# A change to a kernel

A Trainium2 kernel in Tile for eight cores. Each change is traced through the code before it is run; then its result is given, and at the end why.

## The inputs

From the reference program:

~~~python
D_MODEL = 1024
BATCH = 1
SEQ = 256
DEPTH = 2
HEAD_DIM = 64
Q_BLOCK = 128
A_HEADS = 4
A_QK = A_HEADS * 2 * HEAD_DIM
A_V = A_HEADS * 2 * HEAD_DIM
B_HEADS = 8
B_W = B_HEADS * HEAD_DIM
GRID_W = 64
NA_ROWS_MAX = 8
NA_COLS = 16
C_HEADS = 8
C_W = C_HEADS * HEAD_DIM
C_CONFIGS = ((128, 1), (512, 4), (2048, 16))
T5_BUCKETS = 32
T5_MAX_DIST = 1024
T5_HEADS = A_HEADS + C_HEADS
D_FF = 2816
N_BRANCH = 3
IN_SPLITS = [A_QK, A_QK, A_V, B_W, B_W, B_W, C_W, C_W, C_W]
IN_COLS = sum(IN_SPLITS) + N_BRANCH * D_MODEL
EPS = 1e-6
kernel_name = "hybrid_gated_diff_na_dilated_encoder"
_drawn_inputs = setup_float32
def setup_float32(seed: int = 0) -> dict:
    key = jax.random.key(0)
    ks = jax.random.split(key, 26)
    nrm = lambda k, shape, s: jax.random.normal(k, shape, jnp.float32) * s
    gain = lambda k, shape: 1.0 + 0.05 * jax.random.normal(k, shape, jnp.float32)
    D = D_MODEL
    return {
        "x": nrm(ks[0], (BATCH, SEQ, D), 1.0),
        "g_ff1": gain(ks[1], (DEPTH, D)),
        "w1_ff1": nrm(ks[2], (DEPTH, D, D_FF), D ** -0.5),
        "w3_ff1": nrm(ks[3], (DEPTH, D, D_FF), D ** -0.5),
        "w2_ff1": nrm(ks[4], (DEPTH, D_FF, D), D_FF ** -0.5),
        "g_mix": gain(ks[5], (DEPTH, D)),
        "w_in": nrm(ks[6], (DEPTH, D, IN_COLS), D ** -0.5),
        "lam_q1": nrm(ks[7], (DEPTH, HEAD_DIM), 0.1),
        "lam_k1": nrm(ks[8], (DEPTH, HEAD_DIM), 0.1),
        "lam_q2": nrm(ks[9], (DEPTH, HEAD_DIM), 0.1),
        "lam_k2": nrm(ks[10], (DEPTH, HEAD_DIM), 0.1),
        "subln_g": gain(ks[11], (DEPTH, 2 * HEAD_DIM)),
        "na_rpb": nrm(ks[12], (DEPTH, B_HEADS, 2 * NA_ROWS_MAX - 1, 2 * NA_COLS - 1), 0.5),
        "t5_table": nrm(ks[13], (T5_BUCKETS, T5_HEADS), 0.5),
        "w_br_a": nrm(ks[14], (DEPTH, A_V, D), A_V ** -0.5),
        "w_br_b": nrm(ks[15], (DEPTH, B_W, D), B_W ** -0.5),
        "w_br_c": nrm(ks[16], (DEPTH, C_W, D), C_W ** -0.5),
        "w_o": nrm(ks[17], (DEPTH, D, D), D ** -0.5),
        "g_ff2": gain(ks[18], (DEPTH, D)),
        "w1_ff2": nrm(ks[19], (DEPTH, D, D_FF), D ** -0.5),
        "w3_ff2": nrm(ks[20], (DEPTH, D, D_FF), D ** -0.5),
        "w2_ff2": nrm(ks[21], (DEPTH, D_FF, D), D_FF ** -0.5),
        "g_final": gain(ks[22], (D,)),
    }
def setup_float32(seed=0):
    import zlib
    import numpy as np
    out = dict(_drawn_inputs(seed))
    spreads = {}
    factors = {'lam_q2': 5.341}
    for name, (base, spread) in spreads.items():
        noise = np.random.default_rng([zlib.crc32(name.encode()), seed]).standard_normal(out[name].shape)
        drawn = base * np.exp(spread * noise) if base else spread * noise
        out[name] = __import__('jax').numpy.asarray(drawn.astype(out[name].dtype))
    for name, factor in factors.items():
        out[name] = (out[name] * factor).astype(out[name].dtype)
    return out
def setup_inputs():
    return {k: jnp.asarray(v).astype(jnp.bfloat16) for k, v in setup_float32(0).items()}
~~~

## The kernel

This version passes the check below.

~~~python
import math
from contextlib import ExitStack
import ml_dtypes
import numpy as np
import concourse.bass as bass
from concourse import mybir
BF = mybir.dt.bfloat16
F32 = mybir.dt.float32
I32 = mybir.dt.int32
ALU = mybir.AluOpType
ACT = mybir.ActivationFunctionType
AX = mybir.AxisListType
GROUPS = [list(range(8))]
NEG = -1.0e30
EPS = 1e-6
MAGIC = 1597463007
C2, C1, C0 = (float(c) for c in np.polyfit(*(lambda t: (t, t ** -0.5))(1.0 + 0.0715 * np.cos((np.arange(64) + 0.5) * np.pi / 64)), 2))
CORES = ("core_a", "core_b", "hbm")
def input_shard_spec():
    cols = (None, None, CORES)
    return {
        "w1_ff1": cols, "w3_ff1": cols, "w2_ff1": (None, CORES, None),
        "w1_ff2": cols, "w3_ff2": cols,
        "w_o": cols, "w_br_a": cols, "w_br_b": cols, "w_br_c": cols,
        "g_mix": (None, CORES), "g_ff2": (None, CORES), "g_final": (CORES,),
    }
def t5_buckets(rel):
    rel = np.asarray(rel)
    n = np.abs(rel)
    nf = np.maximum(n, 1).astype(np.float32)
    large = 8 + (np.log(nf / np.float32(8)) / np.float32(math.log(1024 / 8)) * np.float32(8)).astype(np.int32)
    large = np.minimum(large, 15)
    return np.where(rel > 0, 16, 0) + np.where(n < 8, n, large)
def constants():
    parts, at = [], {}
    def put(name, a):
        full = np.zeros((128, a.shape[1]), np.float32)
        full[: a.shape[0]] = a
        at[name] = (sum(p.shape[1] for p in parts), a.shape[1])
        parts.append(full)
    eye = np.eye(128, dtype=np.float32)
    put("eye", eye)
    put("flip", eye[::-1])
    e64 = np.eye(64, dtype=np.float32)
    put("flip2", np.concatenate([e64[::-1], e64[::-1]], 1))
    put("eye2", np.concatenate([e64, e64], 0))
    c = 63 - np.arange(128) % 64
    start = np.clip(c - 8, 0, 48)
    kc = np.arange(64)
    ok = (kc[None] >= start[:, None]) & (kc[None] < start[:, None] + 16)
    put("keep", ok.astype(np.float32))
    put("drop", np.where(ok, 0.0, NEG).astype(np.float32))
    rel = np.arange(512) - 255
    mult = (np.abs(rel) <= 64) * 1 + (rel % 4 == 0) * 1 + (rel % 16 == 0) * 1
    logc = np.where(mult > 0, np.log(np.maximum(mult, 1)), NEG).astype(np.float32)
    hi = logc.astype(ml_dtypes.bfloat16).astype(np.float32)
    hot = (t5_buckets(rel)[None] == np.arange(32)[:, None]).astype(np.float32)
    hot = np.concatenate([hot, hi[None], (logc - hi)[None]], 0)
    return np.concatenate(parts, 1).astype(ml_dtypes.bfloat16), at, hot.astype(ml_dtypes.bfloat16)
def kernel(tc, ins, outs):
    nc = tc.nc
    out = outs[0]
    V, S, T = nc.vector, nc.scalar, nc.tensor
    table, at, hot_np = constants()
    table_d = nc.inline_tensor(table, name="ctab")
    hot_d = nc.inline_tensor(hot_np, name="chot")
    with ExitStack() as st:
        wp = st.enter_context(tc.sbuf_pool(name="weights", bufs=1))
        ap = st.enter_context(tc.sbuf_pool(name="acts", bufs=1))
        rp = st.enter_context(tc.sbuf_pool(name="rot", bufs=2))
        r1 = st.enter_context(tc.sbuf_pool(name="half", bufs=1))
        pm = st.enter_context(tc.psum_pool(name="pm", bufs=3))
        py = st.enter_context(tc.psum_pool(name="py", bufs=2))
        px = st.enter_context(tc.psum_pool(name="px", bufs=3))
        dp = st.enter_context(tc.tile_pool(name="dram", bufs=1, space=bass.MemoryType.DRAM))
        st.enter_context(tc.manual_schedule())
        pidv = nc.vector.partition_id()
        def bank(pool=pm, tag="mm"):
            return pool.tile([128, 512], F32, name=tag)
        grow = ap.tile([1, 1024], BF, name="grow")
        S.dma_start(out=grow[:], in_=ins["g_ff1"][0:1, :])
        ctab = ap.tile([128, table.shape[1]], BF, name="ctab")
        eye = ap.tile([128, 128], BF, name="eye")
        S.dma_start(out=eye[:], in_=table_d[:, 0:128])
        hot = ap.tile([34, 512], BF, name="hot")
        S.dma_start(out=hot[:], in_=hot_d[:, :])
        tab2 = ap.tile([34, 2], BF, name="tab2")
        V.memset(tab2[:, 0:1], 0.0)
        V.memset(tab2[:, 1:2], 1.0)
        x_nat = [r1.tile([128, 8, 128], BF, name=f"fo{t}")[:].rearrange("p k r -> p (k r)") for t in range(2)]
        def const(name, p=128):
            if name == "eye":
                return eye[0:p, :]
            o, n = at[name]
            return ctab[0:p, o:o + n]
        issued, queued, mm = [], [], [None]
        def load(dst, src):
            queued.append((dst, src))
        def pump(n, few=3, after=None):
            why = mybir.DependencyInfo(mybir.DependencyClass.Sync, mybir.DependencyReason.DATA)
            for _ in range(min(n, len(queued))):
                dst, src = queued.pop(0)
                i = nc.sync.dma_start(out=dst, in_=src)
                if few and len(issued) >= few:
                    tc.add_manual_dep(i.ins, issued[-few].ins.name, why, reason="few loads in flight")
                if after is not None:
                    tc.add_manual_dep(i.ins, after.ins.name, why, reason="the links are wanted before")
                    after = None
                issued.append(i)
        W = {}
        qa = ap.tile([128, 2, 128], BF, name="qa")
        qb = ap.tile([128, 2, 128], BF, name="qb")
        qc = ap.tile([128, 2, 128], BF, name="qc")
        vt = ap.tile([128, 2, 384], BF, name="vt")
        kt = ap.tile([128, 2, 256], BF, name="kt")
        wbc = [[wp.tile([128, 8, 128], BF, name=f"{z}{l}") for z in ("wb", "wc")] for l in range(2)]
        ones = ap.tile([128, 128], BF, name="ones")
        V.memset(ones[:], 1.0)
        for z in (qa[:], qb[:], qc[:], vt[:]):
            V.memset(z, 0.0)
        def load_ff(name, l, first=False):
            w1 = wp.tile([128, 8, 352], BF, name=f"w1_{name}{l}")
            w3 = wp.tile([128, 8, 352], BF, name=f"w3_{name}{l}")
            w2 = wp.tile([128, 3, 1024], BF, name=f"w2_{name}{l}")
            s1 = ins[f"w1_{name}"][l].rearrange("(k p) f -> p k f", p=128)
            s3 = ins[f"w3_{name}"][l].rearrange("(k p) f -> p k f", p=128)
            if first:
                load(x_nat[0], ins["x"][0, 0:128, :])
            for q in range(2):
                ks = slice(4 * q, 4 * q + 4)
                load(w1[:, ks, :], s1[:, ks, :])
                load(w3[:, ks, :], s3[:, ks, :])
            if first:
                load(x_nat[1], ins["x"][0, 128:256, :])
            if (name, l) == ("ff2", 1):
                s2 = ins["w2_ff2"][1, :, bass.ds(pid * 128, 128)].rearrange("(r q) d -> r q d", r=8)
                w2 = w2[:].rearrange("p c (r d) -> p c r d", r=8)
                for h in range(2):
                    rs = slice(4 * h, 4 * h + 4)
                    for c in range(2):
                        load(w2[:, c, rs, :], s2[rs, c:256:2, :].rearrange("r p d -> p r d"))
                load(w2[0:96, 2, :, :], s2[:, 256:352, :].rearrange("r p d -> p r d"))
            else:
                s2 = ins["w2_ff2"][l, bass.ds(pid * 352, 352), :] if name == "ff2" else ins["w2_ff1"][l]
                load(w2[:, 0:2, :], s2[0:256, :].rearrange("(p c) d -> p c d", p=128))
                load(w2[0:96, 2, :], s2[256:352, :])
            W[name, l] = (w1, w3, w2)
        def load_mix(l):
            w = wp.tile([128, 8, 1152], BF, name=f"win{l}")
            src = ins["w_in"][l].rearrange("(k p) c -> p k c", p=128)
            wv = w[:, :, 0:768].rearrange("p k (t c) -> p k t c", t=3)
            ha = pid // 2
            def halves(dst, s):
                for q in range(2):
                    load(dst[:, 4 * q:4 * q + 4], s[:, 4 * q:4 * q + 4])
            for t in (1, 0, 2):
                halves(wv[:, :, t, 0:128], src[:, :, bass.ds(ha * 128 + 512 * t, 128)])
                load(wv[:, :, t, 128:192], src[:, :, bass.ds(pid * 64 + 1536 + 512 * t, 64)])
                load(wv[:, :, t, 192:256], src[:, :, bass.ds(pid * 64 + 3072 + 512 * t, 64)])
            for n in range(3):
                halves(w[:, :, 768 + 128 * n:896 + 128 * n], src[:, :, bass.ds(pid * 128 + 4608 + 1024 * n, 128)])
            wa = wp.tile([128, 4, 128], BF, name=f"wa{l}")
            wb, wc = wbc[l]
            load(wb[0:64, :, :], ins["w_br_b"][l].rearrange("(h p) d -> p h d", p=64))
            load(wc[64:128, :, :], ins["w_br_c"][l].rearrange("(h p) d -> p h d", p=64))
            load(wa[:], ins["w_br_a"][l].rearrange("(h p) d -> p h d", p=128))
            wo = wp.tile([128, 8, 128], BF, name=f"wo{l}")
            halves(wo[:], ins["w_o"][l].rearrange("(r p) d -> p r d", p=128))
            W["mix", l] = (w, wa, wb, wc, wo)
        load_ff("ff1", 0, first=True)
        pump(8, 0)
        nc.sync.dma_start(out=ctab[:], in_=table_d[:, :])
        pid = nc.sync.partition_id()
        pidp = nc.gpsimd.partition_id()
        fhl = ap.tile([2, 2, 512], BF, name="fhl")
        fd = dp.tile([4, 512], BF, name="fd")
        x_own = ap.tile([128, 2, 128], BF, name="x_own")
        gown = ap.tile([128, 8], BF, name="gown")
        lam_in = ap.tile([128, 2, 4, 64], BF, name="lam_in")
        bias_b = ap.tile([128, 2, 2, 4, 64], BF, name="bias_b")
        bias_a = ap.tile([64, 2, 256], BF, name="bias_a")
        bias_c = ap.tile([128, 2, 2, 256], BF, name="bias_c")
        gfin = ap.tile([128, 128], BF, name="gfin")
        GI = {("mix", 0): 0, ("mix", 1): 1, ("ff2", 0): 2, ("ff2", 1): 3, ("ff1", 1): 4}
        small = nc.gpsimd.dma_start
        def own_loads():
            i = small(out=tab2[0:32, 0:1], in_=ins["t5_table"][:, bass.ds(pidp // 2, 1)])
            tc.add_manual_dep(i.ins, issued[3].ins.name, mybir.DependencyInfo(mybir.DependencyClass.Sync, mybir.DependencyReason.DATA), reason="the first weights go first")
            small(out=tab2[0:32, 1:2], in_=ins["t5_table"][:, bass.ds(pidp + 4, 1)])
            small(out=x_own[:], in_=ins["x"][0, :, bass.ds(pidp * 128, 128)].rearrange("(t p) d -> p t d", p=128))
            small(out=gown[:, 0:2], in_=ins["g_mix"][:, :].rearrange("l p -> p l"))
            small(out=gown[:, 4:5], in_=ins["g_ff1"][1, bass.ds(pidp * 128, 128)].unsqueeze(1))
            small(out=gown[:, 2:4], in_=ins["g_ff2"][:, :].rearrange("l p -> p l"))
            small(out=gown[:, 5:7], in_=ins["subln_g"][:, :].rearrange("l p -> p l"))
        def grid_bias_loads(half):
            rpb = ins["na_rpb"]
            for P in range(2):
                src = rpb[0].flatten()[bass.ds(pidp * 465 + (6 - 2 * half + P) * 31 - 48, 1)]
                for l in range(2):
                    small(out=bias_b[64 * P:64 * P + 64, l, half, :, :], in_=bass.AP(tensor=src.tensor, offset=src.offset + 3720 * l, ap=[[1, 64], [31, 4], [1, 64]]))
        def position_store():
            small(out=fd[:].rearrange("(a b) f -> a b f", a=2), in_=fhl[:])
        def bias_loads():
            src = fd[0:1, bass.ds((1 - pidp % 2) * 64, 256)]
            small(out=bias_a[:], in_=bass.AP(tensor=src.tensor, offset=src.offset, ap=[[1, 64], [128, 2], [1, 256]]))
            fda = fd[:]
            for b in range(2):
                small(out=bias_c[:, :, b, :], in_=bass.AP(tensor=fda.tensor, offset=fda.offset + (2 + b) * 512, ap=[[1, 128], [128, 2], [1, 256]]))
        def lambda_loads():
            for i, nm in enumerate(("lam_q1", "lam_k1", "lam_q2", "lam_k2")):
                small(out=lam_in[:, :, i, :], in_=ins[nm][:, :].partition_broadcast(128))
        def final_loads():
            nc.sync.dma_start(out=gfin[:], in_=ins["g_final"][:].partition_broadcast(128))
        def rsqrt_cols(v, rows=128):
            y = rp.tile([128, 1], F32, name="rs_y")[0:rows]
            t = rp.tile([128, 1], F32, name="rs_t")[0:rows]
            r = rp.tile([128, 1], F32, name="rs_r")[0:rows]
            V.tensor_scalar(y.bitcast(I32), v.bitcast(I32), -0.5, float(MAGIC), op0=ALU.mult, op1=ALU.add)
            V.tensor_scalar(t, y, v, y, op0=ALU.mult, op1=ALU.mult)
            V.tensor_scalar(r, t, C2, C1, op0=ALU.mult, op1=ALU.add)
            V.tensor_scalar(r, r, t, C0, op0=ALU.mult, op1=ALU.add)
            return y, r
        def mean_eps(total, n):
            v = rp.tile([128, 1], F32, name="rs_v")
            V.tensor_scalar(v[:], total, 1.0 / n, EPS, op0=ALU.mult, op1=ALU.add)
            return v[:]
        class Norm:
            pass
        def newton(nm, column=False):
            y, t = rsqrt_cols(nm.v)
            nm.dg = rp.tile([128, 128], BF, name="diag")
            V.tensor_scalar(nm.dg[:], const("eye"), y, t, op0=ALU.mult, op1=ALU.mult)
            if column:
                nm.rs = rp.tile([128, 1], F32, name="rs")
                V.tensor_tensor(nm.rs[:], y, t, op=ALU.mult)
        def spread(nm):
            bp = bank(px, "x")
            T.matmul(bp[:, 0:128], ones[:], nm.dg[:], start=True, stop=True)
            nm.bc = rp.tile([128, 128], F32, name="bc")
            S.copy(nm.bc[:], bp[:, 0:128])
        N = [Norm(), Norm()]
        gcol = ap.tile([128, 8], F32, name="gcol")
        junk = ap.tile([128, 1024], BF, name="junk")
        def first_gain():
            b = bank(px, "x")
            for k in range(8):
                T.matmul(b[:, k:k + 1], grow[0:1, 128 * k:128 * k + 128], ones[0:1, 0:1], start=k == 0, stop=k == 7)
            V.tensor_copy(gcol[:], b[:, 0:8])
        def zeros():
            for l in range(2):
                nc.gpsimd.memset(wbc[l][0][64:128, :, :], 0.0)
                nc.gpsimd.memset(wbc[l][1][0:64, :, :], 0.0)
        def first(t):
            h = rp.tile([128, 8, 128], BF, name=f"xall{t}")
            for q in range(2):
                b = bank(py, "y")
                for k in range(4):
                    T.matmul(b[:, 128 * k:128 * k + 128], x_nat[t][:, 512 * q + 128 * k:512 * q + 128 * k + 128], const("eye"), start=k == 0, stop=k == 3)
                if q:
                    for k in range(4):
                        S.activation(h[:, 4 + k, :], b[:, 128 * k:128 * k + 128], ACT.Copy, scale=gcol[:, 4 + k:5 + k])
                    continue
                V.tensor_tensor(h[:, 4 * q:4 * q + 4, :], b[:].rearrange("p (k r) -> p k r", k=4), gcol[:, 4 * q:4 * q + 4].unsqueeze(2).to_broadcast([128, 4, 128]), op=ALU.mult)
            N[t].x = h
        def first_stat(t):
            ssq = rp.tile([128, 1], F32, name="ssq")
            S.activation(junk[:], x_nat[t], ACT.Square, accum_out=ssq[:])
            N[t].v = mean_eps(ssq[:], 1024)
        def positions():
            fps = bank(px, "x")
            T.matmul(fps[0:2, :], tab2[:], hot[:], start=True, stop=True)
            V.tensor_copy(fhl[:, 0, :], fps[0:2, :])
            V.tensor_tensor(fhl[:, 1, :], fps[0:2, :], fhl[:, 0, :], op=ALU.subtract)
        load_mix(0)
        pump(3, 0)
        pump(9)
        own_loads()
        first_gain()
        first(0)
        first_stat(0)
        FC = (128, 128, 96)
        xres = [ap.tile([128, 128], F32, name=f"xres{t}") for t in range(2)]
        gvec = ap.tile([128, 8], F32, name="gvec")
        gsc = ap.tile([128, 5], F32, name="gsc")
        reye = {scale: ap.tile([128, 128], F32, name=f"reye{int(1 / scale)}") for scale in (0.25, 0.5)}
        def own_residual():
            V.tensor_copy(gvec[:, 0:7], gown[:, 0:7])
            for c0, n, scale in ((0, 2, 0.25), (2, 2, 0.5), (4, 1, 0.25)):
                V.tensor_scalar(gsc[:, c0:c0 + n], gown[:, c0:c0 + n], scale, None, op0=ALU.mult)
            for scale, e in reye.items():
                V.tensor_scalar(e[:], const("eye"), 1.0 / scale, None, op0=ALU.mult)
            b = bank(px, "x")
            for t in range(2):
                T.matmul(b[:, 128 * t:128 * t + 128], x_own[:, t, :], const("eye"), start=t == 0, stop=t == 1)
            for t in range(2):
                V.tensor_copy(xres[t][:], b[:, 128 * t:128 * t + 128])
        coef = ap.tile([128, 2], F32, name="coef")
        gsub = ap.tile([128, 2], F32, name="gsub")
        def tables():
            bb = bias_b[:].rearrange("p l h r k -> p (l h r) k")
            V.tensor_tensor(bb, bb, const("keep").unsqueeze(1).to_broadcast([128, 16, 64]), op=ALU.mult)
            V.tensor_tensor(bb, bb, const("drop").unsqueeze(1).to_broadcast([128, 16, 64]), op=ALU.add)
            for l in range(2):
                lam_init = 0.8 - 0.6 * math.exp(-0.3 * l)
                pr = ap.tile([128, 2, 64], F32, name=f"lampr{l}")
                sm = ap.tile([128, 4], F32, name=f"lamsm{l}")
                V.tensor_tensor(pr[:], lam_in[:, l, 0:4:2, :], lam_in[:, l, 1:4:2, :], op=ALU.mult)
                V.reduce_sum(sm[:, 0:2], pr[:], axis=AX.X)
                S.activation(sm[:, 2:4], sm[:, 0:2], ACT.Exp)
                V.memset(coef[:, l:l + 1], 1.0)
                V.tensor_scalar(coef[64:128, l:l + 1], sm[64:128, 3:4], sm[64:128, 2:3], -lam_init, op0=ALU.subtract, op1=ALU.add)
                V.tensor_scalar(gsub[:, l:l + 1], gvec[:, 5 + l:6 + l], 1.0 - lam_init, None, op0=ALU.mult)
        class Gather:
            def __init__(self, scale, gcol, weights, base=0, sizes=FC):
                self.scale, self.gcol, self.weights, self.sizes = scale, gcol, weights, sizes
                self.ga = [[r1.tile([128, 8, 128], BF, name=f"ga{t}{base + c}") for c in range(len(sizes))] for t in range(2)]
                self.xall = [rp.tile([128, 8, 128], BF, name=f"xall{t}") for t in range(2)]
                self.sall = [rp.tile([128, 8, 1], F32, name=f"sall{t}") for t in range(2)]
                outs = [z[:] for t in range(2) for z in (*self.ga[t], self.xall[t], self.sall[t])]
                self.ctx = tc.collective(replica_groups=GROUPS, shared_outs=outs, sems=len(outs))
                self.cc = self.ctx.__enter__()
                self.used = 0
                self.b = [None, None]
            def gather(self, dst, src, n=128):
                inc = self.cc.remote_dma_broadcast_einops(dst[0:n], src[0:n], remote_sem=self.cc.sems[self.used], repeat="R p f -> S p R f")
                self.cc.wait_inc(self.cc.sems[self.used], inc, acquire=[dst[0:n]])
                self.used += 1
            def send(self, t, c, g):
                self.gather(self.ga[t][c], g, self.sizes[c])
            def residual(self, t):
                self.b[t] = bank(px, "x")
                if self.gcol is None:
                    T.matmul(self.b[t][:, 0:128], xres[t][:], reye[self.scale][:], start=True, stop=False)
                else:
                    T.matmul(self.b[t][:, 0:128], reye[self.scale][:], xres[t][:], start=True, stop=False)
            def add(self, t, c):
                n = self.sizes[c]
                for r in range(8):
                    w, g = self.weights(r, c), self.ga[t][c][0:n, r, :]
                    if self.gcol is None:
                        w, g = g, w
                    mm[0] = T.matmul(self.b[t][:, 0:128], w, g, start=False, stop=(c == len(self.sizes) - 1 and r == 7))
            def emit(self, t):
                b = self.b[t]
                xg = r1.tile([128, 128], BF, name=f"xg{t}")
                V.tensor_scalar(xg[:], b[:, 0:128], gsc[:, self.gcol:self.gcol + 1], None, op0=ALU.mult)
                sq = r1.tile([128, 128], BF, name=f"sq{t}")
                S.activation(sq[:], b[:, 0:128], ACT.Square, scale=self.scale)
                self.gather(self.xall[t], xg)
                N[t] = Norm()
                N[t].x, N[t].sq, N[t].b = self.xall[t], sq, b
            def keep(self, t):
                V.tensor_scalar(xres[t][:], N[t].b[:, 0:128], self.scale, None, op0=ALU.mult)
            def stat(self, t):
                sp = bank(px, "x")
                T.matmul(sp[:, 0:1], N[t].sq[:], ones[:, 0:1], start=True, stop=True)
                ss = r1.tile([128, 1], F32, name=f"ss{t}")
                V.tensor_copy(ss[:], sp[:, 0:1])
                self.gather(self.sall[t], ss)
            def close(self):
                self.ctx.__exit__(None, None, None)
            def variance(self, t):
                j = rp.tile([128, 8], F32, name="rs_j")
                v = rp.tile([128, 1], F32, name="rs_v")
                V.tensor_scalar(j[:], self.sall[t][:, :, 0], 1.0 / 1024, EPS / 8, op0=ALU.mult, op1=ALU.add, accum_out=v[:])
                return v[:]
            def scales(self, t, column=False):
                N[t].v = self.variance(t)
                newton(N[t], column)
            def sums(self, column=False):
                last = len(self.sizes) - 1
                for t in range(2):
                    self.residual(t)
                for c in range(last + 1):
                    self.add(0, c)
                self.emit(0)
                for c in range(last):
                    self.add(1, c)
                self.stat(0)
                self.add(1, last)
                self.emit(1)
                self.keep(0)
                self.stat(1)
                self.keep(1)
                self.scales(0, column)
        class Exchange:
            def __init__(self, scale, gcol, buf):
                self.scale, self.gcol = scale, gcol
                self.ya = [r1.tile([128, 8, 128], BF, name=f"ga{t}{buf}") for t in range(2)]
                self.xall = [rp.tile([128, 8, 128], BF, name=f"xall{t}") for t in range(2)]
                self.sall = [rp.tile([128, 8, 1], F32, name=f"sall{t}") for t in range(2)]
                outs = [z[:] for t in range(2) for z in (self.ya[t], self.xall[t], self.sall[t])]
                self.ctx = tc.collective(replica_groups=GROUPS, shared_outs=outs, sems=6)
                self.cc = self.ctx.__enter__()
            def send(self, t, y):
                cc = self.cc
                inc = cc.remote_dma_broadcast_einops(self.ya[t][:], y[:], remote_sem=cc.sems[t], rearrange="R p S f -> S p R f")
                cc.wait_inc(cc.sems[t], inc, acquire=[self.ya[t][:]])
            def sum(self, t):
                cc = self.cc
                b = bank(px, "x")
                T.matmul(b[:, 0:128], reye[self.scale][:], xres[t][:], start=True, stop=False)
                for r in range(8):
                    T.matmul(b[:, 0:128], const("eye"), self.ya[t][:, r, :], start=False, stop=r == 7)
                xg = r1.tile([128, 128], BF, name=f"xg{t}")
                V.tensor_scalar(xg[:], b[:, 0:128], gsc[:, self.gcol:self.gcol + 1], None, op0=ALU.mult)
                sq = r1.tile([128, 128], BF, name=f"sq{t}")
                S.activation(sq[:], b[:, 0:128], ACT.Square, scale=self.scale)
                inc = cc.remote_dma_broadcast_einops(self.xall[t][:], xg[:], remote_sem=cc.sems[2 + t], repeat="R p f -> S p R f")
                cc.wait_inc(cc.sems[2 + t], inc, acquire=[self.xall[t][:]])
                N[t] = Norm()
                N[t].x, N[t].sq, N[t].b = self.xall[t], sq, b
            def keep(self, t):
                V.tensor_scalar(xres[t][:], N[t].b[:, 0:128], self.scale, None, op0=ALU.mult)
            def stat(self, t):
                cc = self.cc
                sp = bank(px, "x")
                T.matmul(sp[:, 0:1], N[t].sq[:], ones[:, 0:1], start=True, stop=True)
                ss = r1.tile([128, 1], F32, name=f"ss{t}")
                V.tensor_copy(ss[:], sp[:, 0:1])
                inc = cc.remote_dma_broadcast_einops(self.sall[t][:], ss[:], remote_sem=cc.sems[4 + t], repeat="R p f -> S p R f")
                cc.wait_inc(cc.sems[4 + t], inc, acquire=[self.sall[t][:]])
            def close(self):
                self.ctx.__exit__(None, None, None)
            def scales(self, t, column=False):
                j = rp.tile([128, 8], F32, name="rs_j")
                v = rp.tile([128, 1], F32, name="rs_v")
                V.tensor_scalar(j[:], self.sall[t][:, :, 0], 1.0 / 1024, EPS / 8, op0=ALU.mult, op1=ALU.add, accum_out=v[:])
                N[t].v = v[:]
                newton(N[t], column)
        def ff(name, l, t, X=None, hooks={}, kparts=1):
            run = lambda k: [f() for f in hooks.get(k, ())]
            w1, w3, w2 = W[name, l]
            gs = []
            h = N[t].x
            bs = [bank() for c in range(3)]
            def up(c, j, k0, k1):
                n = FC[c]
                cols = slice(256, 352) if c == 2 else bass.ds(c, 128, step=2)
                for k in range(k0, k1):
                    T.matmul(bs[c][0:n, 128 * j:128 * j + 128], (w1, w3)[j][:, k, cols], h[:, k, :], start=(k == 0 and j == 0), stop=(k == 7 and j == 1))
            def act(c):
                n = FC[c]
                s = rp.tile([128, 2, 128], BF, name="s")
                V.tensor_tensor(s[0:n], bs[c][0:n, 0:256].rearrange("p (a r) -> p a r", a=2), N[t].bc[0:n].unsqueeze(1).to_broadcast([n, 2, 128]), op=ALU.mult)
                th = rp.tile([128, 128], F32, name="th")
                S.activation(th[0:n], s[0:n, 0, :], ACT.Tanh, scale=0.5)
                return n, th, s
            def prod(n, th, s):
                u = rp.tile([128, 128], BF, name="u")
                V.tensor_tensor(u[0:n], s[0:n, 0, :], s[0:n, 1, :], op=ALU.mult)
                return n, th, u
            def gate(c, n, th, u):
                g = rp.tile([128, 128], BF, name=f"g{c}")
                V.scalar_tensor_tensor(g[0:n], th[0:n], 1.0, u[0:n], op0=ALU.add, op1=ALU.mult)
                gs.append(g)
                if X:
                    X.send(t, c, g)
            if kparts > 1:
                for c in range(3):
                    for j in range(2):
                        up(c, j, 0, 4)
                run("part")
            k0 = 0 if kparts == 1 else 4
            for j in range(2):
                up(0, j, k0, 8)
            run("up0")
            for j in range(2):
                up(1, j, k0, 8)
            run("up1")
            a0 = prod(*act(0))
            up(2, 0, k0, 8)
            a1 = act(1)
            gate(0, *a0)
            run("mid")
            a1 = prod(*a1)
            up(2, 1, k0, 8)
            a2 = act(2)
            gate(1, *a1)
            gate(2, *prod(*a2))
            run("up2")
            if X:
                return None
            ys = [bank(py, "y"), bank(py, "y")]
            for c in range(3):
                for j in range(8):
                    mm[0] = T.matmul(ys[j // 4][:, 128 * (j % 4):128 * (j % 4) + 128], w2[0:FC[c], c, 128 * j:128 * j + 128], gs[c][0:FC[c], :], start=(c == 0 and j % 4 == 0), stop=(c == 2 and j % 4 == 3))
                if c == 0:
                    run("down0")
            y = r1.tile([128, 8, 128], BF, name=f"y{t}")
            for q in range(2):
                S.copy(y[:, 4 * q:4 * q + 4, :].rearrange("p k r -> p (k r)"), ys[q][:])
            run("down")
            return y
        def qkv(l, t, hooks):
            w = W["mix", l][0]
            h = N[t].x
            b = bank()
            order = (256, 384, 0, 128)
            for i, c0 in enumerate(order):
                for k in range(8):
                    T.matmul(b[:, c0:c0 + 128], w[:, k, c0:c0 + 128], h[:, k, :], start=(i == 0 and k == 0), stop=(i == 3 and k == 7))
            hooks[0]()
            bv = bank()
            for k in range(8):
                T.matmul(bv[:, 0:256], h[:, k, :], w[:, k, 512:768], start=k == 0, stop=k == 7)
            hooks[1]()
            bc, rs = N[t].bc, N[t].rs
            V.tensor_tensor(kt[:, :, 128 * t:128 * t + 128], b[:, 256:512].rearrange("p (a r) -> p a r", a=2), bc[:].unsqueeze(1).to_broadcast([128, 2, 128]), op=ALU.mult)
            par = pidv % 2
            for m in range(2):
                ps = slice(64 * m, 64 * m + 64)
                V.scalar_tensor_tensor(qa[ps, t, 64 * m:64 * m + 64], b[ps, bass.ds(par * 64, 64)], 0.125, bc[ps, bass.ds(par * 64, 64)], op0=ALU.mult, op1=ALU.mult)
            V.scalar_tensor_tensor(qb[0:64, t, :], b[0:64, 128:256], 0.125, bc[0:64], op0=ALU.mult, op1=ALU.mult)
            V.scalar_tensor_tensor(qc[64:128, t, :], b[64:128, 128:256], 0.125, bc[64:128], op0=ALU.mult, op1=ALU.mult)
            S.activation(vt[:, t, 0:192], bv[:, 0:192], ACT.Copy, scale=rs[:, 0:1])
            S.activation(vt[:, t, 320:384], bv[:, 192:256], ACT.Copy, scale=rs[:, 0:1])
        def gates(l, t, hold=False):
            w = W["mix", l][0]
            h = N[t].x
            b = bank()
            def part(n):
                for k in range(8):
                    T.matmul(b[:, 128 * n:128 * n + 128], w[:, k, 768 + 128 * n:896 + 128 * n], h[:, k, :], start=(n == 0 and k == 0), stop=(n == 2 and k == 7 and not hold))
            return b, part
        def warm(b, n, end=False):
            for i in range(n):
                T.matmul(b[:, 384:512], const("eye"), const("eye"), start=False, stop=end and i == n - 1)
        def gates_act(t, b):
            z = r1.tile([128, 3, 128], BF, name=f"z{t}")
            V.tensor_tensor(z[:], b[:, 0:384].rearrange("p (n r) -> p n r", n=3), N[t].bc[:].unsqueeze(1).to_broadcast([128, 3, 128]), op=ALU.mult)
            tg = r1.tile([128, 384], F32, name=f"tg{t}")
            S.activation(tg[:], z[:].rearrange("p n r -> p (n r)"), ACT.Tanh, scale=0.5)
            return tg
        def scores_a(l, t):
            b = bank()
            T.matmul(b[:, 0:256], const("flip2", 64), bias_a[:, 1 - t, :], start=True, stop=False)
            T.matmul(b[:, 0:256], qa[:, t, :], kt[:, 0, :], start=False, stop=True)
            return b
        def scores_bc(l, t):
            b = bank(py, "y")
            T.matmul(b[:, 0:256], const("flip"), bias_b[:, l, t, :, :].rearrange("p r k -> p (r k)"), start=True, stop=False)
            T.matmul(b[:, 256:512], const("flip"), bias_c[:, 1 - t, 0, :], start=False, stop=False)
            T.matmul(b[:, 256:512], const("flip"), bias_c[:, 1 - t, 1, :], start=False, stop=False)
            T.matmul(b[:, 0:256], qb[:, t, :], kt[:, 1, :], start=False, stop=False)
            T.matmul(b[:, 256:512], qc[:, t, :], kt[:, 1, :], start=False, stop=True)
            return b
        def row_max(b, n, name):
            nm = rp.tile([128, 2], F32, name="nm" + name)
            V.tensor_reduce(nm[:, 0:n], b[:, 0:256 * n].rearrange("p (a k) -> p a k", a=n), axis=AX.X, op=ALU.max, negate=True)
            return nm
        def exps(b, nm, n, name):
            p = rp.tile([128, n, 256], BF, name="p" + name)
            den = rp.tile([128, 2], F32, name="den" + name)
            for i in range(n):
                S.activation(p[:, i, :], b[:, 256 * i:256 * i + 256], ACT.Exp, bias=nm[:, i:i + 1], scale=1.0, accum_out=den[:, i:i + 1])
            return p, den
        def inverse(den, n, name):
            rd = rp.tile([128, 2], F32, name="rd" + name)
            V.reciprocal(rd[:, 0:n], den[:, 0:n])
            return rd
        def diag_a(l, rd):
            da = rp.tile([128, 64], BF, name="da")
            V.tensor_scalar(da[:], const("eye2"), rd[:, 0:1], coef[:, l:l + 1], op0=ALU.mult, op1=ALU.mult)
            return da
        def turn_a(p, da):
            b = bank()
            for kh in range(2):
                T.matmul(b[:, 64 * kh:64 * kh + 64], p[:, 0, 128 * kh:128 * kh + 128], da[:], start=kh == 0, stop=kh == 1)
            return b
        def diag_bc(rd):
            db = rp.tile([128, 2, 128], BF, name="db")
            for i in range(2):
                V.tensor_scalar(db[:, i, :], const("eye"), rd[:, i:i + 1], None, op0=ALU.mult)
            return db
        def turn_bc(p, db):
            pt = bank()
            for kh in range(2):
                for i in range(2):
                    T.matmul(pt[:, 256 * kh + 128 * i:256 * kh + 128 * i + 128], p[:, i, 128 * kh:128 * kh + 128], db[:, i, :], start=(kh == 0 and i == 0), stop=(kh == 1 and i == 1))
            sb = rp.tile([128, 512], BF, name="sb")
            S.copy(sb[:], pt[:])
            return sb
        def values_bc(t, sb):
            ob = bank(px, "x")
            for kh in range(2):
                for i in range(2):
                    T.matmul(ob[:, 0:128], vt[:, kh, 128 + 128 * i:256 + 128 * i], sb[:, 256 * kh + 128 * i:256 * kh + 128 * i + 128], start=(kh == 0 and i == 0), stop=(kh == 1 and i == 1))
            o = r1.tile([128, 128], BF, name=f"obc{t}")
            S.copy(o[:], ob[:, 0:128])
            return o
        def copy_a(sa, t, turned):
            V.tensor_copy(sa[:, :, t, :], turned[:, 0:128].rearrange("p (kh q) -> p kh q", kh=2))
        def values_a(sa):
            b = bank(px, "x")
            for kh in range(2):
                T.matmul(b[:, 0:128], sa[:, kh, :, :], vt[:, kh, 0:128], start=kh == 0, stop=kh == 1)
            on = rp.tile([128, 128], BF, name="on")
            sq = rp.tile([128, 128], F32, name="sqa")
            ss = rp.tile([128, 1], F32, name="ssa")
            of = rp.tile([128, 128], F32, name="of")
            V.tensor_copy(of[:], b[:, 0:128])
            V.scalar_tensor_tensor(sq[:], of[:], 1.0, of[:], op0=ALU.mult, op1=ALU.mult, accum_out=ss[:])
            nc.gpsimd.tensor_copy(on[:], of[:])
            return on, ss
        def norm_a(l, on, ss):
            y, t = rsqrt_cols(mean_eps(ss[:], 128))
            dg = rp.tile([128, 128], BF, name="dga")
            V.tensor_scalar(dg[:], const("eye"), y, t, op0=ALU.mult, op1=ALU.mult)
            bt = bank(px, "x")
            T.matmul(bt[:, 0:128], on[:], dg[:], start=True, stop=True)
            o = r1.tile([128, 128], BF, name="oa")
            V.tensor_scalar(o[:], bt[:, 0:128], gsub[:, l:l + 1], None, op0=ALU.mult)
            return o
        def merge(l, t, oa, obc, tg):
            _, wa, wb, wc, wo = W["mix", l]
            b = bank()
            for i, w in enumerate((wb, wc)):
                for h in range(8):
                    T.matmul(b[:, 128 + 128 * i:256 + 128 * i], w[:, h, :], obc[:, h, :], start=(i == 0 and h == 0), stop=False)
            for h in range(4):
                T.matmul(b[:, 0:128], wa[:, h, :], oa[:, 2 * h:2 * h + 2, 64 * t:64 * t + 64], start=False, stop=h == 3)
            gm = rp.tile([128, 384], F32, name="gm")
            m1 = rp.tile([128, 128], F32, name="m1")
            m = r1.tile([128, 128], BF, name=f"m{t}")
            V.scalar_tensor_tensor(gm[:, 128:384], tg[:, 128:384], 1.0, b[:, 128:384], op0=ALU.add, op1=ALU.mult)
            V.scalar_tensor_tensor(gm[:, 0:128], tg[:, 0:128], 1.0, b[:, 0:128], op0=ALU.add, op1=ALU.mult)
            V.tensor_tensor(m1[:], gm[:, 128:256], gm[:, 256:384], op=ALU.add)
            V.tensor_tensor(m[:], m1[:], gm[:, 0:128], op=ALU.add)
            return m
        def ff_stage(name, l, pend, gcol, buf, column=False):
            own = {"up1": [lambda: spread(N[1])]}
            if pend is None:
                hooks = {"part": [lambda: newton(N[0])], "up0": [lambda: spread(N[0]), lambda: first(1)], "up2": [lambda: first_stat(1), lambda: newton(N[1])]}
                own = {"up0": [positions, own_residual], "up1": [lambda: spread(N[1])]}
            elif isinstance(pend, Gather):
                hooks = {"up0": [lambda: pend.scales(1)], "up1": [lambda: spread(N[0])]}
            else:
                hooks = {"up1": [lambda: spread(N[0])], "mid": [lambda: pend.sum(1)], "up2": [lambda: pend.keep(1)], "down0": [lambda: pend.stat(1)], "down": [lambda: pend.scales(1)]}
            if pend:
                pump(3, 3, mm[0])
            y = ff(name, l, 0, None, hooks, kparts=1 if pend else 2)
            if pend:
                pend.close()
            X = Exchange(0.25, gcol, buf)
            X.send(0, y)
            if pend is None:
                grid_bias_loads(0)
            hooks = {**own, "mid": [lambda: X.sum(0)], "up2": [lambda: X.keep(0)], "down0": [lambda: X.stat(0)], "down": [lambda: X.scales(0, column)]}
            y = ff(name, l, 1, None, hooks)
            X.send(1, y)
            if pend is None:
                position_store()
                bulk_loads()
            return X
        def bulk_loads():
            pump(11)
            load_ff("ff2", 0)
            load_ff("ff1", 1)
            load_mix(1)
            load_ff("ff2", 1)
            final_loads()
            pump(14 + 18)
        def mix_stage(l, X):
            if l:
                pump(99, 3, mm[0])
            qkv(l, 0, (lambda: (X.sum(1), spread(N[0])), lambda: (X.stat(1), X.keep(1), X.close())))
            if l == 0:
                bias_loads()
                grid_bias_loads(1)
                lambda_loads()
                zeros()
            g0, part = gates(l, 0)
            for n in range(3):
                part(n)
            X.scales(1, True)
            if l == 0:
                tables()
            tg = [gates_act(0, g0)]
            qkv(l, 1, (lambda: spread(N[1]), lambda: None))
            sa = [scores_a(l, t) for t in range(2)]
            sb = [scores_bc(l, t) for t in range(2)]
            na = [row_max(sa[t], 1, "a") for t in range(2)]
            pa = [exps(sa[t], na[t], 1, "a") for t in range(2)]
            da = [diag_a(l, inverse(pa[0][1], 1, "a"))]
            nb = [row_max(sb[0], 2, "b")]
            da.append(diag_a(l, inverse(pa[1][1], 1, "a")))
            nb.append(row_max(sb[1], 2, "b"))
            pb = [exps(sb[t], nb[t], 2, "b") for t in range(2)]
            g1, part = gates(l, 1, True)
            part(0)
            sat = rp.tile([128, 2, 2, 64], BF, name="sa")
            for t in range(2):
                copy_a(sat, t, turn_a(pa[t][0], da[t]))
                warm(g1, 4)
            part(1)
            db0 = diag_bc(inverse(pb[0][1], 2, "b"))
            on, ss = values_a(sat)
            sb0 = turn_bc(pb[0][0], db0)
            part(2)
            db1 = diag_bc(inverse(pb[1][1], 2, "b"))
            sb1 = turn_bc(pb[1][0], db1)
            warm(g1, 4)
            ob = [values_bc(0, sb0)]
            oa = norm_a(l, on, ss)
            ob.append(values_bc(1, sb1))
            warm(g1, 10, True)
            tg.append(gates_act(1, g1))
            ball = [r1.tile([128, 8, 128], BF, name=f"ga{t}0") for t in range(2)]
            oall = r1.tile([128, 8, 128], BF, name="ga02")
            with tc.collective(replica_groups=GROUPS, shared_outs=[oall[:], ball[0][:], ball[1][:]], sems=3) as cc:
                for i, (dst, src) in enumerate(((ball[0], ob[0]), (oall, oa), (ball[1], ob[1]))):
                    inc = cc.remote_dma_broadcast_einops(dst[:], src[:], remote_sem=cc.sems[i], repeat="R p f -> S p R f")
                    cc.wait_inc(cc.sems[i], inc, acquire=[dst[:]])
            wo = W["mix", l][4]
            X = Gather(0.5, GI["ff2", l], lambda r, c: wo[:, r, :], 1, (128,))
            for t in range(2):
                X.send(t, 0, merge(l, t, oall, ball[t], tg[t]))
            X.sums()
            return X
        X = ff_stage("ff1", 0, None, GI["mix", 0], 0, True)
        X = mix_stage(0, X)
        X = ff_stage("ff2", 0, X, GI["ff1", 1], 1)
        X = ff_stage("ff1", 1, X, GI["mix", 1], 2, True)
        pend = mix_stage(1, X)
        pend.close()
        w2 = W["ff2", 1][2]
        X = Gather(0.25, None, lambda r, c: w2[0:FC[c], c, r, :])
        ff("ff2", 1, 0, X, {"up0": [lambda: pend.scales(1)], "up1": [lambda: spread(N[0])]})
        ff("ff2", 1, 1, X, {"up1": [lambda: spread(N[1])]})
        def finish(t):
            X.residual(t)
            for c in range(3):
                X.add(t, c)
            b = X.b[t]
            xf = r1.tile([128, 128], BF, name=f"xg{t}")
            fq = r1.tile([128, 128], BF, name=f"sq{t}")
            fs = r1.tile([128, 1], F32, name=f"ss{t}")
            V.scalar_tensor_tensor(xf[:], b[:, 0:128], 0.25, gfin[:], op0=ALU.mult, op1=ALU.mult)
            S.activation(fq[:], b[:, 0:128], ACT.Square, scale=0.25, accum_out=fs[:])
            X.gather(X.xall[t], xf)
            X.gather(X.sall[t], fs)
        def store(t):
            y, r = rsqrt_cols(X.variance(t))
            fo = r1.tile([128, 8, 128], BF, name=f"fo{t}")
            for q in range(2):
                V.tensor_scalar(fo[:, 4 * q:4 * q + 4, :], X.xall[t][:, 4 * q:4 * q + 4, :], y, r, op0=ALU.mult, op1=ALU.mult)
                nc.sync.dma_start(out=out[0, 128 * t:128 * t + 128, 512 * q:512 * q + 512], in_=fo[:, 4 * q:4 * q + 4, :].rearrange("p k r -> p (k r)"))
        finish(0)
        finish(1)
        X.close()
        for t in range(2):
            store(t)
~~~

## The check

Each version is built for the chip and then run in the instruction-level simulator with its race detector on. The run must end, and the outputs must be finite and agree with the reference within bounds. A version can fail by a data race, a semaphore race, a deadlock, NaN or inf, wrong values, a read of memory that it has not written, or a refusal by the build. The simulator fills memory that was never written with NaN and refuses most reads of bytes that still belong to an earlier tile. Tile gives a tile its slot at its first write; tiles of one tag take their slots in the order in which the code first writes them, while other ready work may be reordered; a deadlock over slots is found when the kernel is built.

## Change 1, to the kernel above

~~~diff
--- before.py
+++ after.py
@@ -208,7 +208,7 @@
                 small(out=bias_c[:, :, b, :], in_=bass.AP(tensor=fda.tensor, offset=fda.offset + (2 + b) * 512, ap=[[1, 128], [128, 2], [1, 256]]))
         def lambda_loads():
             for i, nm in enumerate(("lam_q1", "lam_k1", "lam_q2", "lam_k2")):
-                small(out=lam_in[:, :, i, :], in_=ins[nm][:, :].partition_broadcast(128))
+                nc.sync.dma_start(out=lam_in[:, :, i, :], in_=ins[nm][:, :].partition_broadcast(128))
         def final_loads():
             nc.sync.dma_start(out=gfin[:], in_=ins["g_final"][:].partition_broadcast(128))
         def rsqrt_cols(v, rows=128):
@@ -296,10 +296,11 @@
                 V.tensor_copy(xres[t][:], b[:, 128 * t:128 * t + 128])
         coef = ap.tile([128, 2], F32, name="coef")
         gsub = ap.tile([128, 2], F32, name="gsub")
-        def tables():
+        def mask_tables():
             bb = bias_b[:].rearrange("p l h r k -> p (l h r) k")
             V.tensor_tensor(bb, bb, const("keep").unsqueeze(1).to_broadcast([128, 16, 64]), op=ALU.mult)
             V.tensor_tensor(bb, bb, const("drop").unsqueeze(1).to_broadcast([128, 16, 64]), op=ALU.add)
+        def lambda_tables():
             for l in range(2):
                 lam_init = 0.8 - 0.6 * math.exp(-0.3 * l)
                 pr = ap.tile([128, 2, 64], F32, name=f"lampr{l}")
@@ -646,15 +647,19 @@
             X.send(0, y)
             if pend is None:
                 grid_bias_loads(0)
+                position_store()
             hooks = {**own, "mid": [lambda: X.sum(0)], "up2": [lambda: X.keep(0)], "down0": [lambda: X.stat(0)], "down": [lambda: X.scales(0, column)]}
             y = ff(name, l, 1, None, hooks)
             X.send(1, y)
             if pend is None:
-                position_store()
+                bias_loads()
+                grid_bias_loads(1)
                 bulk_loads()
             return X
         def bulk_loads():
-            pump(11)
+            pump(6)
+            lambda_loads()
+            pump(5)
             load_ff("ff2", 0)
             load_ff("ff1", 1)
             load_mix(1)
@@ -666,21 +671,19 @@
                 pump(99, 3, mm[0])
             qkv(l, 0, (lambda: (X.sum(1), spread(N[0])), lambda: (X.stat(1), X.keep(1), X.close())))
             if l == 0:
-                bias_loads()
-                grid_bias_loads(1)
-                lambda_loads()
                 zeros()
             g0, part = gates(l, 0)
             for n in range(3):
                 part(n)
             X.scales(1, True)
-            if l == 0:
-                tables()
             tg = [gates_act(0, g0)]
             qkv(l, 1, (lambda: spread(N[1]), lambda: None))
             sa = [scores_a(l, t) for t in range(2)]
+            na = [row_max(sa[t], 1, "a") for t in range(2)]
+            if l == 0:
+                mask_tables()
+                lambda_tables()
             sb = [scores_bc(l, t) for t in range(2)]
-            na = [row_max(sa[t], 1, "a") for t in range(2)]
             pa = [exps(sa[t], na[t], 1, "a") for t in range(2)]
             da = [diag_a(l, inverse(pa[0][1], 1, "a"))]
             nb = [row_max(sb[0], 2, "b")]
~~~

### Trace

**Step 1. Hunks in order.**
- `lambda_loads`: the four broadcasts into `lam_in` move from the gpsimd queue to `nc.sync`.
- `tables` is split into `mask_tables` (`bias_b`, `const("keep")`, `const("drop")`) and `lambda_tables` (`lam_in`, `coef`, `gsub`, `gvec`).
- `ff_stage`: `position_store()` (reads `fhl`, writes `fd`) moves from after the second `ff` to just after `grid_bias_loads(0)`, ahead of the second `ff`. `bias_loads()` and `grid_bias_loads(1)` take its old place.
- `bulk_loads`: `pump(11)` becomes `pump(6)`, `lambda_loads()`, `pump(5)`.
- `mix_stage`: the three loads and the `tables()` call leave. `row_max` of `sa` moves ahead of the two table functions, which now stand before `scores_bc`.

**Step 2. `lambda_loads` on the sync queue.** Is the transfer legal there? It is a plain bf16 to bf16 copy, with no cast and no accumulation. The Trainium skill's page "DMA: Bandwidth & Descriptors" ties only cast and accumulation to the GpSimd queue, and transpose to the other two. Each transfer has 128 partitions and 2 runs of 64 elements per partition, so 256 runs over 16 engines, far under 65,535 per engine. `lam_in` has the slices `i` = 0, 1, 2, 3 all written, and `lambda_tables` reads `0:4:2` and `1:4:2`, which is the same set. The operand is legal and complete.

**Step 3. The split pump.** Do the counts still cover the first mix weights? `load_ff("ff1", 0, first=True)` queues 1 + 4 + 1 + 2 = 8, all taken by `pump(8, 0)`. `load_mix(0)` queues 3 × 4 = 12 for q, k and v, 6 for the gates, 3 for `wb`, `wc`, `wa` and 2 for `wo`: 23. `pump(3, 0)` and `pump(9)` take 12, leaving 11. Then 6 + 5 = 11. The six are the gate columns and the five are the branch weights and `wo`. `lambda_loads` does not append to `issued`, so the chain `issued[-few]` is untouched. The count agrees.

**Step 4. `wbc` and `zeros`.** The upper half of `wb` and the lower half of `wc` are cleared by `zeros()`, still called at `l == 0` in `mix_stage`, while `load` writes the other halves. `merge` reads both later. Nothing moved here except its neighbours on the gpsimd queue.

**Step 5. `position_store` at its new place.** Its line is `small(out=fd[:].rearrange("(a b) f -> a b f", a=2), in_=fhl[:])`, reading all of `fhl`, shape [2, 2, 512]. Who writes `fhl` before it? The only writers are in `positions`: `V.tensor_copy(fhl[:, 0, :], fps[0:2, :])` and `V.tensor_tensor(fhl[:, 1, :], ...)`. Neither a memset nor a load names `fhl` elsewhere; its allocation is only `ap.tile([2, 2, 512], BF, name="fhl")`.

Where is `positions` called? At top level, after `own_loads()`, come `first_gain()`, `first(0)` and `first_stat(0)`; `positions` is not among them. It appears once, in `ff_stage`: `own = {"up0": [positions, own_residual], "up1": [lambda: spread(N[1])]}`.

**Step 6. Which `ff` call runs `own`?** With `pend is None` the first call, `ff(name, l, 0, None, hooks, kparts=2)`, gets `hooks` with keys `part` (`newton(N[0])`), `up0` (`spread(N[0])`, `first(1)`) and `up2` (`first_stat(1)`, `newton(N[1])`). None is `positions`. Only afterwards is `hooks = {**own, "mid": ..., ...}` formed, and the second call `ff(name, l, 1, None, hooks)` runs `run("up0")` and so `positions`.

The written order after the change is therefore: first `ff`, `X.send(0, y)`, `grid_bias_loads(0)`, `position_store()` reading `fhl`, then the second `ff`, where `positions` writes `fhl`. In the version before, the store followed the second `ff`, hence followed the writes.

**Step 7. Could dependency tracking restore the order?** Tile derives edges from the order in which accesses are written. At the store, no earlier write of `fhl` exists, so no read-after-write edge can be drawn. What it can draw is the reverse: the later `V.tensor_copy` into `fhl[:, 0, :]` must wait for the store to have read. That edge fixes the wrong order on every schedule. Tile also gives a slot at the first write, and here the first access is a read. So the store reads 2 partitions × 1024 bf16 elements that nothing has written, which the simulator holds as NaN. Whether the builder itself stops on such a read cannot be seen in the printed lines.

**Step 8. What follows from it.** `bias_loads()` after the second `ff` reads `fd` into `bias_a` and `bias_c`. These enter `scores_a` and `scores_bc` as matmul operands, so NaN would reach the scores, the maxima and the output if the read itself were not refused. No second `position_store()` remains: the old call line was removed.

**Step 9. `bias_loads` and `grid_bias_loads(1)` earlier.** `bias_loads` follows the store into `fd` in written order, so that pair is ordered, though its content is not valid. `grid_bias_loads(1)` writes `bias_b[..., 1, :, :]` for both `P` and both `l`; with half 0 already loaded, the whole of `bias_b` is written before `mask_tables`.

**Step 10. The new place of the tables.** Does any reader precede them? `scores_a` reads `bias_a`, `qa`, `kt` only. `scores_bc` reads `bias_b` and stands after `mask_tables`. `diag_a` reads `coef` and `norm_a` reads `gsub`; both follow `lambda_tables`. `gvec` is written by `own_residual` in the second `ff`. The two `sa` banks are allocated in the same sequence in tag `mm`; `row_max` allocates `nma` twice with no other tile of that tag between. This part holds.

**Step 11. Weighing.** The forecast rests on step 6: `position_store()` is met before `positions` has written `fhl`, on every schedule, since the trace order itself is inverted. The read of never-written memory should be met before the NaN it would spread to scores and outputs. A builder refusal of a read without a writer is the lesser alternative, and NaN reported downstream is another. The remaining hunks show no fault.

Verdict before the run: it reads memory that it has not written, or goes out of bounds (chance of passing: 3 in 100).

### Result

The version read memory that it had not written, or went out of bounds.

~~~text
concourse.bass_interp.WorkerFailure: Worker process crashed during simulation: 4 (exit code 1), 5 (exit code 1), 7 (exit code 1), 8 (exit code 1)
Worker 4 raised RuntimeError: Attempt to read data for sbuf tensor fhl_164 (id: 26) accessed memory that's uninitialized
(The other workers' errors are in this exception's `raised`, and on stderr.)
~~~

## Trying a fix

Steps 5 to 7 found this fault: worker 4's uninitialized sbuf tensor `fhl_164` (id 26) is the `fhl` that the early `position_store()` reads. A repair must place the store after `positions` and before `bias_loads()`; the hook directly behind `positions` keeps it early.

~~~diff
--- before.py
+++ after.py
@@ -634,5 +634,5 @@
             if pend is None:
                 hooks = {"part": [lambda: newton(N[0])], "up0": [lambda: spread(N[0]), lambda: first(1)], "up2": [lambda: first_stat(1), lambda: newton(N[1])]}
-                own = {"up0": [positions, own_residual], "up1": [lambda: spread(N[1])]}
+                own = {"up0": [positions, position_store, own_residual], "up1": [lambda: spread(N[1])]}
             elif isinstance(pend, Gather):
                 hooks = {"up0": [lambda: pend.scales(1)], "up1": [lambda: spread(N[0])]}
@@ -648,5 +648,4 @@
             if pend is None:
                 grid_bias_loads(0)
-                position_store()
             hooks = {**own, "mid": [lambda: X.sum(0)], "up2": [lambda: X.keep(0)], "down0": [lambda: X.stat(0)], "down": [lambda: X.scales(0, column)]}
             y = ff(name, l, 1, None, hooks)
~~~

Both slices of `fhl` are now written before the store reads them, and `fd` is filled before `bias_loads()`. The store runs once, since `own` serves only the second `ff` of the first stage. The new risk is its place on the gpsimd queue ahead of the sends of `X.sum(0)`: it waits for `positions`, which depends on earlier loads only, so no cycle is seen. A second fault in the moved loads remains possible. Chance of passing: 88 in 100.

The patched version passed the check.

The run confirms that with the store behind `positions` the whole change passes the check; it was not run on a chip. The patch cures the fault and gives up only the store's place ahead of the second `ff`. By the code, its old place, before `bias_loads()`, would also do; that was not run. The try's "which depends on earlier loads only" is false: `positions` also needs `V.memset(tab2[:, 1:2], 1.0)` and a free `px` bank.

## Why change 1 failed

The deciding rule comes from the code and the stated check: the writer must be written before the reader, and unwritten bytes may as a rule not be read. Before the change, the store stood after the second `ff`, whose hooks had already run `positions`.

A chip would be harmed (not run). By the code, leftover bytes would go to `fd`, `bias_a` and `bias_c`, and so into the scores, with nothing to store the right values later.

The trace in hindsight. The forecast was right, and steps 5 to 7 decided it. Step 10 is false in "`scores_a` reads `bias_a`, `qa`, `kt` only": it also reads `const("flip2", 64)`, a slice of `ctab`, which is loaded right after `pump(8, 0)`, so the conclusion stands. The counts hold: 8 and 23 queued loads, 11 remaining, 256 runs, 1024 elements on each of 2 partitions. Step 7 left open whether the builder refuses such a read; the result settles that it does not, since the failure came during simulation. Step 8's downstream NaN was not reached. The patched version passed with the other hunks in place, as step 11 expected of them.

To carry over. When a store is moved ahead of a call that takes hooks, find which call's hook list actually runs the writer of the stored tile; here the writer was hidden in a dictionary used only by the second call.
